# A change to a kernel

A Trainium2 kernel in Tile for eight cores. Each change is traced through the code before it is run; then its result is given, and at the end why.

## The inputs

From the reference program:

~~~python
D_MODEL = 1024
BATCH = 1
SEQ = 1024
DEPTH = 2
HEAD_DIM = 64
N_A_LAYERS = DEPTH // 2
N_B_LAYERS = DEPTH - N_A_LAYERS
MEM_LEN = 256
MEM_HEADS = 4
MEM_W = MEM_HEADS * HEAD_DIM
CONV_W = D_MODEL - MEM_W
CONV_K = 31
NSA_HEADS = (D_MODEL - MEM_W) // HEAD_DIM
NSA_W = NSA_HEADS * HEAD_DIM
NSA_KV_GROUPS = 2
HEADS_PER_GROUP = NSA_HEADS // NSA_KV_GROUPS
CMP_L = 32
CMP_STRIDE = 16
CMP_HID = 256
SEL_L = 64
N_SEL = 16
WIN = 512
Q_BLOCK = 128
D_FF = 4 * D_MODEL
KV_W = 6 * NSA_KV_GROUPS * HEAD_DIM
A_IN_W = 2 * CONV_W + MEM_W
B_IN_W = NSA_W + MEM_W + 3 * NSA_HEADS
kernel_name = 'yoco_conformer_nsa_hybrid'
~~~

The reference program's inputs, by name, type and shape, before any split over the cores:

~~~text
x: bfloat16 [1, 1024, 1024]
mem: bfloat16 [1, 256, 1024]
norm_mix_g: bfloat16 [2, 1024]
norm_mlp_g: bfloat16 [2, 1024]
mem_norm_g: bfloat16 [1024]
w_mem_kv: bfloat16 [2, 1024, 512]
mem_q_norm_g: bfloat16 [2, 64]
mem_k_norm_g: bfloat16 [2, 64]
w_out: bfloat16 [2, 1024, 1024]
w_mlp_in: bfloat16 [2, 1024, 4096]
w_mlp_out: bfloat16 [2, 4096, 1024]
a_w_in: bfloat16 [1, 1024, 1792]
a_b_glu: bfloat16 [1, 1536]
a_dw: bfloat16 [1, 31, 768]
a_dw_b: bfloat16 [1, 768]
a_ln_g: bfloat16 [1, 768]
a_ln_b: bfloat16 [1, 768]
b_w_in: bfloat16 [1, 1024, 1060]
b_gate_b: bfloat16 [1, 36]
b_q_norm_g: bfloat16 [1, 64]
kv_norm_g: bfloat16 [1024]
w_kv: bfloat16 [1024, 768]
k_norm_g: bfloat16 [3, 64]
cmp_pe_k: bfloat16 [32, 64]
cmp_pe_v: bfloat16 [32, 64]
cmp_w1_k: bfloat16 [2048, 256]
cmp_w2_k: bfloat16 [256, 64]
cmp_w1_v: bfloat16 [2048, 256]
cmp_w2_v: bfloat16 [256, 64]
~~~

## The kernel

This version passes the check below. Parts that the changes do not touch are left out, as marked.

~~~python
import numpy as np
import ml_dtypes
from concourse import mybir
import concourse.bass as bass
F32 = mybir.dt.float32
BF = mybir.dt.bfloat16
F16 = mybir.dt.float16
I32 = mybir.dt.int32
AF = mybir.ActivationFunctionType
ALU = mybir.AluOpType
AX = mybir.AxisListType
ALL = [list(range(8))]
NEG = -1.0e30
# ... lines 14 to 16 left out
def _tables():
# ... lines 18 to 23 left out
    cm = np.where((n[None, :] * 16 + 31 <= t[:, None]) & (n[None, :] < 63), 0.0, NEG)
    cm = cm.reshape(8, 128, 64)
# ... lines 26 to 42 left out
def kernel(tc, ins, outs):
    nc = tc.nc
    V, S, G, T = nc.vector, nc.scalar, nc.gpsimd, nc.tensor
# ... lines 46 to 53 left out
    with es:
        cp = es.enter_context(tc.sbuf_pool(name="cp", bufs=1))
        wk = es.enter_context(tc.sbuf_pool(name="wk", bufs=1))
        pp = es.enter_context(tc.psum_pool(name="pp", bufs=1))
        def big(shape=(128, 2, 512), dt=F32, name="pbig"):
            return pp.tile(list(shape), dt, tag="big", bufs=2, name=name)
        def small(shape=(128, 512), dt=F32, name="psm"):
            return pp.tile(list(shape), dt, tag="sm", bufs=3, name=name)
        def outp(shape=(128, 6, 65), dt=F32, name="po"):
            return pp.tile(list(shape), dt, tag="po", bufs=1, name=name)
# ... lines 64 to 70 left out
        def drain(*gens):
            for g in gens:
                for _ in g:
                    pass
        def weave(main, side, rate):
            acc = 0.0
            for _ in main:
                acc += rate
                while acc >= 1.0:
                    acc -= 1.0
                    next(side, None)
        x = ins["x"]
        dma = nc.sync.dma_start
        dw_rows = wk.tile([31, 768], BF, tag="q16", name="dw_rows")
# ... lines 85 to 93 left out
        id16, ones16, par16 = hb[:, 0:128], hb[:, 128:256], hb[:, 256:384]
        xm = cp.tile([128, 1024], BF, tag="xm", name="xm")
        dma(out=xm[:], in_=x[0, bass.ds(pid * 128, 128), :])
        xh = cp.tile([32, 1024], BF, tag="mixT", name="xh")
# ... lines 98 to 109 left out
        dgs = [slot([128, 31, 128], BF, f"dg{j}") for j in range(6)]
        for dg in dgs:
            V.memset(dg[0:1, 0, 0:1], 0.0)
        fl = cp.tile([128, 8], F32, name="fl")
# ... lines 114 to 123 left out
        awq = cp.tile([128, 8, 256], BF, tag="r4", bufs=3, name="awq")
        dma(out=awq[:], in_=a_w[:, :, 1536:1792])
        memx = cp.tile([128, 2, 1024], BF, tag="r4", bufs=3, name="memx")
# ... lines 127 to 132 left out
        wmk = []
        def load_wmk(l):
            w = slot([128, 8, 512], BF, f"wmk{l}")
            dma(out=w[:], in_=ins["w_mem_kv"][l, :, :].rearrange("(k p) n -> p k n", p=128))
            wmk.append(w)
        load_wmk(0)
        aw = []
        for i in range(3):
            w = slot([128, 8, 2, 256], BF, f"aw{i}")
            for b in range(2):
                dma(out=w[:, :, b, :], in_=a_w[:, :, b * 768 + i * 256 : b * 768 + (i + 1) * 256])
            aw.append(w)
        gate = [None]
        def touch(w):
            if gate[0] is not None:
                G.tensor_copy(w[0:1, 0, 0:1], gate[0])
        def load_wout(l):
            v = ins["w_out"][l, :, :].rearrange("(k p) n -> p k n", p=128)
            us = []
            for i in range(2):
                w = ring([128, 4, 1024], f"wo{l}_{i}")
# ... lines 154 to 156 left out
                us.append(w)
            return us
        def load_mlp(l):
            vi = ins["w_mlp_in"][l, :, :].rearrange("(k p) n -> p k n", p=128)
            vo = ins["w_mlp_out"][l, :, :].rearrange("(f p) n -> p f n", p=128)
            wi, wo = [], []
            for i in range(8):
# ... lines 164 to 171 stand in the diff
                wo.append(w)
            return wi, wo
        wo0 = load_wout(0)
        mlp0 = load_mlp(0)
        mhalf = cp.tile([128, 1], F32, name="mhalf")
        V.memset(mhalf[:], -0.5)
        def rsqrt(dst, src, eps):
            p, n = src.shape
            if n > 8:
                ve = wk.tile([128, n], F32, tag="rq_v", name="ve")
                V.tensor_scalar(out=ve[0:p, :], in0=src, scalar1=eps, scalar2=None, op0=ALU.add)
# ... lines 183 to 187 left out
                for it in range(2):
                    V.tensor_tensor(out=t[0:p, :], in0=y, in1=y, op=ALU.mult)
                    V.scalar_tensor_tensor(out=t[0:p, :], in0=t[0:p, :], scalar=-0.5, in1=ve[0:p, :], op0=ALU.mult, op1=ALU.mult)
                    V.scalar_tensor_tensor(out=(dst if it == 1 else y), in0=t[0:p, :], scalar=1.5, in1=y, op0=ALU.add, op1=ALU.mult)
                return
            ve = wk.tile([128, 16], F32, tag="ve", bufs=2, name="ve")
            V.tensor_scalar(out=ve[0:p, 0:n], in0=src, scalar1=eps, scalar2=None, op0=ALU.add)
            G.tensor_tensor(out=dst, in0=ve[0:p, 0:n], in1=mhalf[0:p, :].to_broadcast([p, n]), op=ALU.pow)
        def sumsq(src, dst):
            p, n = src.shape
# ... lines 198 to 204 stand in the diff
            return wk.tile([128, 4], F32, tag="ss", bufs=4, name="ss")
        def norm_split(src, rs, g):
            h32 = cp.tile([128, 1024], F32, tag="xres", bufs=2, name="h32")
            V.scalar_tensor_tensor(out=h32[:], in0=src, scalar=rs[:, :], in1=g[:, :], op0=ALU.mult, op1=ALU.mult)
            hi = wk.tile([128, 1024], F16, tag="h16", bufs=2, name="hi")
            S.copy(hi[:], h32[:])
# ... lines 211 to 227 stand in the diff
            if gap is None and out_lo is None:
                V.tensor_tensor(out=view(out3), in0=src3, in1=view(rb), op=ALU.mult)
                yield
                return
            tmp = wk.tile([128, 4, 64], F32, tag="htmp", bufs=2, name="htmp")
            V.tensor_tensor(out=tmp[:, 0:nh, :], in0=src3, in1=rb, op=ALU.mult)
            if gap is not None:
                gbc = gap.unsqueeze(1).to_broadcast([128, nh, 64])
                dst = out3 if out_lo is None else tmp[:, 0:nh, :]
                V.tensor_tensor(out=dst, in0=tmp[:, 0:nh, :], in1=gbc, op=ALU.mult)
            if out_lo is not None:
                V.tensor_copy(out3, tmp[:, 0:nh, :])
                V.tensor_tensor(out=out_lo, in0=tmp[:, 0:nh, :], in1=out3, op=ALU.subtract)
            yield
        def normed(xin, rs):
            xn = wk.tile([128, 1024], F16, tag="h16", bufs=2, name="xn")
            V.tensor_scalar(out=xn[:, 0:512], in0=xin[:, 0:512], scalar1=rs[:], scalar2=None, op0=ALU.mult)
            S.activation(xn[:, 512:1024], xin[:, 512:1024], AF.Copy, scale=rs[:])
            pts = []
            for b in range(2):
                pt = small([128, 4, 128], F16, "ptn")
# ... lines 249 to 256 left out
        def transpose8(h, p):
            pt = small([128, 8, 128], F16, "ptr")
# ... lines 259 to 261 left out
        km0 = cp.tile([128, 4, 256], F16, tag="km", name="km0")
        vm0 = cp.tile([128, 2, 4, 65], F16, tag="vm", name="vm0")
# ... lines 264 to 271 left out
        V.tensor_scalar(out=dwT[:], in0=dwt[:, :, 0:31], scalar1=0.5, scalar2=None, op0=ALU.mult)
# ... lines 273 to 287 left out
        bd = [build(0, V, 8), build(1, V, 8), build(2, S, 8), build(3, G, 8), build(4, G, 8), build(5, V, 8)]
# ... lines 289 to 299 left out
        V.scalar_tensor_tensor(out=h_h[0:32, :], in0=xh[:], scalar=rs_h[0:32, :], in1=gb["mix0"][0:32, :], op0=ALU.mult, op1=ALU.mult)
        hT = cp.tile([128, 8, 160], F16, tag="hTt", bufs=2, name="hT")
        hTl = cp.tile([128, 8, 128], F16, tag="hTt", bufs=2, name="hTl")
        pt = transpose8(h_m, 128)
        V.tensor_copy(hT[:, 0:4, 32:160], pt[:, 0:4, :])
        S.copy(hT[:, 4:8, 32:160], pt[:, 4:8, :])
        pt = transpose8(h_h, 32)
        V.tensor_copy(hT[:, :, 0:32], pt[:, :, 0:32])
        next(bd[2])
        drain(bd[0])
        pvt = small([128, 256], BF, "pvt")
# ... lines 311 to 313 left out
        pv = cp.tile([128, 30], F32, name="pv")
        V.tensor_copy(pv[:], pvt[:, 0:30])
# ... lines 316 to 319 left out
        V.tensor_scalar(out=gk[:, 0:3], in0=gk[:, 0:3], scalar1=gk[:, 3:4], scalar2=0.125, op0=ALU.mult, op1=ALU.mult)
        bgh = cp.tile([128, 6], F32, name="bgh")
        V.tensor_scalar(out=bgh[:], in0=pv[:, 6:12], scalar1=0.5, scalar2=None, op0=ALU.mult)
        lnp = cp.tile([128, 12], F32, name="lnp")
        V.tensor_scalar(out=lnp[:], in0=pv[:, 18:30], scalar1=0.5, scalar2=None, op0=ALU.mult)
        mixT = cp.tile([128, 8, 128], F16, tag="mixT", name="mixT0")
# ... lines 326 to 331 stand in the diff
        rs_a = []
        for a in range(2):
            sumsq(memx[:, a, :], sa_[:, a : a + 1])
            rs_a.append(rms_of(sa_[:, a : a + 1]))
        pt = transpose8(h_ml, 128)
        S.copy(hTl[:], pt[:])
        pair = [norm_split(memx[:, a, :], rs_a[a], gb["mem"]) for a in range(2)]
        for i, dst in enumerate((memT, memTl)):
            for a in range(2):
                pt = transpose8(pair[a][i], 128)
# ... lines 342 to 347 stand in the diff
                    T.matmul(pq[:], hTl[:, k, :], awq[:, k, :], start=False, stop=(k == 7))
                qm0 = wk.tile([128, 4, 2, 64], F16, tag="qm0", name="qm0")
                drain(headnorm(pq[:].rearrange("p (h d) -> p h d", h=4), 4, None, qm0[:, :, 0, :], qm0[:, :, 1, :]))
        next(bd[3])
        next(bd[3])
# ... lines 353 to 355 left out
        wkvB = cp.tile([128, 8, 256], BF, tag="r4", bufs=3, name="wkvB")
        wbs = [slot([128, 8, 512], BF, f"wb{i}") for i in range(2)]
        wbg = cp.tile([128, 8, 36], BF, name="wbg")
        dma(out=wkvA[:], in_=kvv[:, :, 256:768])
        dma(out=wkvB[:], in_=kvv[:, :, 0:256])
        for i in range(2):
            dma(out=wbs[i][:], in_=bwv[:, :, i * 512 : (i + 1) * 512])
        dma(out=wbg[:], in_=bwv[:, :, 1024:1060])
        gateb = cp.tile([128, 36], BF, name="gateb")
# ... lines 365 to 370 stand in the diff
            dma(out=w[:], in_=ins["cmp_w1_" + nm_][:, :].rearrange("(k p) n -> p k n", p=128))
            w1.append(w)
            w = cp.tile([128, 2, 64], BF, name="w2" + nm_)
            dma(out=w[:], in_=ins["cmp_w2_" + nm_][:, :].rearrange("(k p) n -> p k n", p=128))
            w2.append(w)
        pe_rows = cp.tile([16, 2, 128], BF, name="pe_rows")
        for i, nm_ in enumerate(("k", "v")):
            dma(out=pe_rows[:, i, :], in_=ins["cmp_pe_" + nm_][:, :].rearrange("(a b) d -> a (b d)", b=2))
        Kmem, Vmem = [], []
        def mem_kv0():
            pms = []
            for a in range(2):
                asl = slice(a * 128, (a + 1) * 128)
                pm = small([128, 512], F32, "pm")
                for k in range(8):
                    T.matmul(pm[:], memT[:, k, asl], wmk[0][:, k, :], start=(k == 0), stop=False, skip_group_check=True)
                for k in range(8):
                    T.matmul(pm[:, 0:256], memTl[:, k, asl], wmk[0][:, k, 0:256], start=False, stop=(k == 7), skip_group_check=True)
                S.copy(vm0[:, a, :, 0:64], pm[:, 256:512].rearrange("p (h d) -> p h d", h=4))
                kn = wk.tile([128, 4, 3, 64], F16, tag="kn0", bufs=1, name="kn0")
                hn = headnorm(pm[:, 0:256].rearrange("p (h d) -> p h d", h=4), 4, gm[:, 0, :], kn[:, :, 0, :], kn[:, :, 2, :])
                next(hn)
                yield
                drain(hn)
                V.tensor_copy(kn[:, :, 1, :], kn[:, :, 0, :])
                yield
                pk = small([128, 2, 4, 128], F16, "pk")
                for h in range(4):
                    T.transpose(pk[:, 0, h, :], kn[:, h, 0:2, :].rearrange("p a d -> p (a d)"), id16)
                    T.transpose(pk[0:64, 1, h, :], kn[:, h, 2, :], id16)
                V.tensor_copy(kd0[:, :, asl], pk[:, 0, :, :])
                S.copy(km0[0:64, :, asl], pk[0:64, 1, :, :])
                yield
            Kmem.append((kd0, km0))
            Vmem.append(vm0)
# ... lines 406 to 432 stand in the diff
        def query_copy(qt, h0, nh):
            qa = wk.tile([128, 6, 128], F16, tag="qa", bufs=2, name="qa")
            G.tensor_copy(qa[:, 0:nh, :], qt[:, h0 : h0 + nh, :])
            return qa
        def with_max(qa, nh, m):
            nm = wk.tile([128, 6], F16, tag="nm", bufs=3, name="nm")
            V.tensor_scalar(out=nm[:, 0:nh], in0=m[:, 0:nh], scalar1=PAD, scalar2=-1.0, op0=ALU.max, op1=ALU.mult)
            per = (nh + 1) // 2
            for b in range(2):
                pr = small([128, 512], F32, "pr")
                for i in range(per):
# ... lines 444 to 451 stand in the diff
                mk = mask_of(kt)
                for b in range(2):
                    o = st[0:np_, b, 0 : per * 128]
                    k_of(kt, b, o, qa, mk is None)
                    if mk is not None:
                        T.matmul(o, idb[0:np_, 0:np_], mk.unsqueeze(1).to_broadcast([np_, per, 128]), start=False, stop=True)
                pt = wk.tile([128, 2, 384], F16, tag="pt", bufs=3, name="pt")
                S.activation(pt[0:np_, :, 0 : per * 128], st[0:np_, :, 0 : per * 128], AF.Exp)
                pts.append(pt)
            def values(kt):
                for h in range(nh):
                    T.matmul(
                        po[:, h, :],
                        pts[kt][0:np_, h // per, (h % per) * 128 : (h % per + 1) * 128],
                        v_of(kt, h),
                        start=(kt == 0 and h == 0),
                        stop=(kt == tiles - 1),
                        skip_group_check=True,
                    )
            scores(0)
            yield
            for kt in range(1, tiles):
                scores(kt)
                yield
                values(kt - 1)
                yield
            values(tiles - 1)
            done(po)
            yield
# ... lines 481 to 485 left out
        def mem_attention(l, qts, out3):
            pairs = list(zip(Kmem[l], qts))
            last = len(pairs) - 1
            m = wk.tile([128, 6], F32, tag="m6", bufs=3, name="m6")
            for b in range(2):
                pm = small([128, 2, 256], F32, "pms")
                for h in range(2):
                    for i, (kt_, q) in enumerate(pairs):
                        T.matmul(pm[:, h, :], q[:, 2 * b + h, :], kt_[:, 2 * b + h, :], start=(i == 0), stop=(i == last))
                V.tensor_reduce(out=m[:, 2 * b : 2 * b + 2], in_=pm[:], axis=AX.X, op=ALU.max)
            qa = query_copy(qts[-1], 0, 4)
            yield
            per = with_max(qa, 4, m)
            yield
            pairs[-1] = (Kmem[l][-1], qa)
            def k_of(kt, b, o, qa, stop):
                for h in range(2):
                    for i, (kt_, q) in enumerate(pairs):
                        T.matmul(o[:, h * 128 : (h + 1) * 128], kt_[:, 2 * b + h, kt * 128 : (kt + 1) * 128], q[:, 2 * b + h, :], start=(i == 0), stop=(i == last))
            def done(po):
                rc = recip_sum(po, 4)
                V.tensor_tensor(out=out3, in0=po[:, 0:4, 0:64], in1=rc[:, 0:4].unsqueeze(2).to_broadcast([128, 4, 64]), op=ALU.mult)
            yield from weighted(4, qa, per, 2, k_of, lambda kt, h: Vmem[l][:, kt, h, :], lambda kt: None, 128, done)
        def mem_branch0():
            yield from mem_kv0()
            pqt = small([128, 4, 128], F16, "pqt0")
            for h in range(4):
                T.transpose(pqt[:, h, :], qm0[:, h, :, :].rearrange("p a d -> p (a d)"), id16)
# ... lines 514 to 517 left out
            S.copy(qth[0:64, :, :], pqt[0:64, :, :])
            yield
            mo = wk.tile([128, 4, 64], F16, tag="kk", name="mo")
            yield from mem_attention(0, (qt0, qth), mo[:])
            ptm = small([128, 2, 128], F16, "ptm")
            for i in range(2):
# ... lines 524 to 553 stand in the diff
        proj(2)
        next(mb)
        proj(3)
        next(bd[3])
        drain(bd[2])
        drain(bd[1])
        proj(4)
        proj(5)
# ... lines 562 to 591 stand in the diff
        rsqrt(rl[:], mv_[:, 1:2], 1e-5)
        nb = wk.tile([128, 1], F32, tag="nb", name="nb")
        V.scalar_tensor_tensor(out=nb[:], in0=mv_[:, 0:1], scalar=-1.0, in1=rl[:], op0=ALU.mult, op1=ALU.mult)
        yn = wk.tile([128, 768], F16, tag="h16", bufs=2, name="yn")
        V.tensor_scalar(out=yn[:, 0:384], in0=pcf[:, 0:384], scalar1=mv_[:, 0:1], scalar2=rl[:], op0=ALU.subtract, op1=ALU.mult)
# ... lines 597 to 610 stand in the diff
            px = big((128, 2, 512), F32, "px")
            for b in range(2):
                for n, k in enumerate(order):
                    T.matmul(px[:, b, :], mixT[:, k, :], wo[k // 4][:, k % 4, b * 512 : (b + 1) * 512], start=(n == 0), stop=(n == 7))
                cs = slice(b * 512, (b + 1) * 512)
                V.tensor_tensor(out=xo[:, cs], in0=px[:, b, :], in1=xin[:, cs], op=ALU.add)
                sumsq(xo[:, cs], ss[:, b : b + 1])
            V.tensor_tensor(out=ss[:, 0:1], in0=ss[:, 0:1], in1=ss[:, 1:2], op=ALU.add)
            return xo, rms_of(ss[:, 0:1])
        x1, rs_1 = out_proj(mixT, wo0, xm[:], "x1", (6, 7, 0, 1, 2, 3, 4, 5))
        def mlp(l, xin, rs, g, wi, wo, finish, between=None):
            hm = cp.tile([128, 8, 128], F16, tag="hTt", bufs=2, name="hm")
            with_gain(normed(xin, rs), hm, g)
            hid = cp.tile([128, 32, 128], F16, tag="hk", name=f"hid{l}")
            for u in range(8):
                ph = small([128, 4, 128], F32, "ph")
# ... lines 627 to 630 left out
                S.activation(r_[:], ph[:], AF.Relu)
                V.tensor_tensor(out=hid[:, 4 * u : 4 * u + 4, :], in0=r_[:], in1=r_[:], op=ALU.mult)
# ... lines 633 to 641 left out
        def fin0(c, px):
            cs = slice(c * 256, (c + 1) * 256)
            V.tensor_tensor(out=x2[:, cs], in0=px[:], in1=x1[:, cs], op=ALU.add)
            sumsq(x2[:, cs], s2_[:, c : c + 1])
        qtm1 = cp.tile([128, 4, 128], F16, tag="qtm", name="qtm1")
        qt1 = cp.tile([128, 12, 128], F16, tag="qt1", name="qt1")
        Kgs = [slot([64, 15, 256], F16, f"Kg{i}") for i in range(2)]
        Vg = slot([128, 15, 256], F16, "Vg")
        Vs = cp.tile([128, 8, 2, 65], F16, tag="v2", name="Vs")
        Vw = cp.tile([128, 5, 2, 65], F16, name="Vw")
        Vc = cp.tile([64, 2, 65], F16, name="Vc")
        Kc = cp.tile([128, 2, 64], F16, name="Kc")
        def fills():
            for t in (qtm1, qt1):
# ... lines 656 to 659 left out
            G.memset(Vw[:, :, :, 64:65], 1.0)
            G.memset(Vc[:, :, 64:65], 1.0)
            G.memset(Kc[64:128, :, :], 0.0)
# ... lines 663 to 672 stand in the diff
        s2s = sum_tile()
        V.tensor_reduce(out=s2s[:, 0:1], in_=s2_[:], axis=AX.X, op=ALU.add)
        rs_x = rms_of(s2s[:, 0:1])
        hkT = cp.tile([128, 8, 128], F16, tag="hTt", bufs=2, name="hkT")
        hqT = cp.tile([128, 8, 128], F16, tag="hTt", bufs=2, name="hqT")
        pts = normed(x2[:], rs_x)
        with_gain(pts, hkT, gT[:, 2, :])
        with_gain(pts, hqT, gT[:, 3, :])
        pkv = small([128, 512], F32, "pkv")
        for k in range(8):
            T.matmul(pkv[:], hkT[:, k, :], wkvA[:, k, :], start=(k == 0), stop=(k == 7))
        kk = wk.tile([128, 4, 64], F16, tag="kk", name="kk")
        hn = headnorm(pkv[:].rearrange("p (a b d) -> p a b d", a=2, d=64)[:, :, 0:2, :], 4, None, kk[:])
# ... lines 686 to 705 stand in the diff
                T.matmul(pcs[64 * p : 64 * p + 64, i, :], csend0[:, i * 64 : (i + 1) * 64], par16[:, p * 64 : (p + 1) * 64], start=True, stop=True)
        csend = wk.tile([128, 4, 64], F16, tag="vsend", bufs=3, name="csend")
        V.tensor_copy(csend[:], pcs[:])
        def allgather(dst, src, pat="R p f -> S p R f", sizes=None):
# ... lines 710 to 713 left out
        Cg = cp.tile([128, 8, 256], F16, tag="r4", bufs=3, name="Cg")
        allgather(Kgs[0][:, 7:15, :], ksend[:, 0:2, :].rearrange("p i t -> p (i t)"))
        allgather(Kgs[1][:, 7:15, :], ksend[:, 2:4, :].rearrange("p i t -> p (i t)"))
# ... lines 717 to 736 stand in the diff
                T.transpose(pt[0:64, h, :], q16[:, c0 + h, :], id16)
# ... lines 738 to 747 stand in the diff
        def value_window(dst, c0, off, n):
            for g in range(2):
                V.tensor_copy(dst[:, :, g, 0:64], Vg[:, bass.ds(dv + off, n), c0 + g * 64 : c0 + (g + 1) * 64])
        acc = cp.tile([128, 12, 64], F32, tag="c3", name="acc")
        def combine(po, g, br, first):
            rc = recip_sum(po, 6)
            V.tensor_tensor(out=rc[:, 0:6], in0=rc[:, 0:6], in1=gates[:, g * 6 : g * 6 + 6, br], op=ALU.mult)
            dst = acc[:, g * 6 : g * 6 + 6, :]
            bc = rc[:, 0:6].unsqueeze(2).to_broadcast([128, 6, 64])
            if first:
                V.tensor_tensor(out=dst, in0=po[:, :, 0:64], in1=bc, op=ALU.mult)
            else:
                tmp = wk.tile([128, 6, 64], F32, tag="ctmp", bufs=1, name="ctmp")
                V.tensor_tensor(out=tmp[:], in0=po[:, :, 0:64], in1=bc, op=ALU.mult)
                G.tensor_tensor(out=dst, in0=dst, in1=tmp[:], op=ALU.add)
        class Branch:
            def __init__(self, br, g, nk, koff, kidx, mask, v_of, mask_of, first):
                self.__dict__.update(locals())
                self.m2 = wk.tile([128, 6, 2], F32, tag="m12", bufs=3, name="m2")
            def maxima(self):
                half = self.nk // 2
                for h in range(6):
                    for i in range(2):
                        o = i * half
                        pf = small([128, 512], F32, "ps1")
                        ms_ = [(c - o, mk) for c, mk in self.mask if o <= c < o + half]
                        T.matmul(pf[:, 0:half], qt1[:, self.g * 6 + h, :], Ka[:, self.kidx, self.koff + o : self.koff + o + half], start=True, stop=not ms_, skip_group_check=True)
                        for i_, (c, mk) in enumerate(ms_):
                            T.matmul(pf[:, c : c + 128], idb, mk, start=False, stop=(i_ + 1 == len(ms_)), skip_group_check=True)
                        V.tensor_reduce(out=self.m2[:, h, i : i + 1], in_=pf[:, 0:half], axis=AX.X, op=ALU.max)
                        yield
            def prepare(self):
                self.qa = query_copy(qt1, self.g * 6, 6)
            def shift(self):
                m = wk.tile([128, 6], F32, tag="m6", bufs=3, name="m6")
                V.tensor_reduce(out=m[:], in_=self.m2[:], axis=AX.X, op=ALU.max)
                self.per = with_max(self.qa, 6, m)
            def apply(self):
                def k_of(kt, b, o, qa, stop):
                    T.matmul(o, Ka[:, self.kidx, self.koff + kt * 128 : self.koff + (kt + 1) * 128], qa[:, b * 3 : b * 3 + 3, :], start=True, stop=stop)
                yield from weighted(6, self.qa, self.per, self.nk // 128, k_of, self.v_of, self.mask_of, 128, lambda po: combine(po, self.g, self.br, self.first))
        slc = [Branch(1, g, 1024, 0, g, ((896, caus),), lambda kt, h, g=g: Vs[:, kt, g, :], lambda kt: causT if kt == 7 else None, True) for g in range(2)]
        win = [Branch(2, g, 640, 384, 2 + g, ((0, far), (512, caus)), lambda kt, h, g=g: Vw[:, kt, g, :], lambda kt: {0: farT, 4: causT}.get(kt), False) for g in range(2)]
        def compress():
# ... lines 792 to 796 left out
            C2 = cp.tile([128, 4, 520], F16, tag="r4", bufs=3, name="C2")
# ... lines 798 to 802 left out
            uu2 = cp.tile([128, 2, 4, 128], F32, tag="r4", bufs=3, name="uu2")
# ... lines 804 to 837 left out
            yield
            pkt = small([128, 128], F16, "pkt")
            T.transpose(pkt[0:64, :], kc16[:, 0, :], id16)
            V.tensor_scalar(out=Kc[0:64, :, :], in0=pkt[0:64, :].rearrange("p (g n) -> p g n", g=2), scalar1=gk[:, 0:1], scalar2=None, op0=ALU.mult)
            yield
        class Compressed:
            def __init__(self, g):
                self.g = g
            def maxima(self):
                g = self.g
                self.m = wk.tile([128, 6], F32, tag="m6", bufs=3, name="m6")
                ps = small([128, 6, 64], F32, "psc")
                T.matmul(ps[:], idb, pc_t[:, 0:64].unsqueeze(1).to_broadcast([128, 6, 64]), start=True, stop=False, skip_group_check=True)
                for h in range(6):
                    T.matmul(ps[:, h, :], qt1[:, g * 6 + h, :], Kc[:, g, :], start=False, stop=(h == 5), skip_group_check=True)
                V.tensor_reduce(out=self.m[:], in_=ps[:], axis=AX.X, op=ALU.max)
                yield
            def prepare(self):
                self.qa = query_copy(qt1, self.g * 6, 6)
            def shift(self):
                with_max(self.qa, 6, self.m)
            def apply(self):
# ... lines 860 to 909 stand in the diff
        V.tensor_copy(mixT1[:, 0:4, :], pt[:, 0:4, :])
        S.copy(mixT1[:, 4:8, :], pt[:, 4:8, :])
        x3, rs_3 = out_proj(mixT1, wo1, x2[:], "x3", range(8))
        out_v = outs[0][0, :, :].rearrange("(r t) d -> t r d", r=8)
        def fin1(c, px):
            cs = slice(c * 256, (c + 1) * 256)
            ob = wk.tile([128, 256], BF, tag="vsend", bufs=3, name="ob")
            V.tensor_tensor(out=ob[:], in0=px[:], in1=x3[:, cs], op=ALU.add)
            fin = cp.tile([128, 8, 256], BF, tag="r4", bufs=3, name="fin")
# ... lines 919 to 921 left out
~~~

## The check

Each version is built for the chip and then run in the instruction-level simulator with its race detector on. The run must end, and the outputs must be finite and agree with the reference within bounds. A version can fail by a data race, a semaphore race, a deadlock, NaN or inf, wrong values, a read of memory that it has not written, or a refusal by the build. The simulator fills memory that was never written with NaN and refuses most reads of bytes that still belong to an earlier tile. Tile gives a tile its slot at its first write; tiles of one tag take their slots in the order in which the code first writes them, while other ready work may be reordered; a deadlock over slots is found when the kernel is built.

## Change 1, to the kernel above

~~~diff
--- before.py
+++ after.py
@@ -164,8 +164,6 @@
                 w = ring([128, 8, 512], f"wi{l}_{i}")
                 dma(out=w[:], in_=vi[:, :, i * 512 : (i + 1) * 512])
                 wi.append(w)
-            if l == 0:
-                load_wmk(1)
             for i in range(8):
                 w = ring([128, 16, 256], f"wp{l}_{i}")
                 dma(out=w[:], in_=vo[:, (i % 2) * 16 : (i % 2 + 1) * 16, (i // 2) * 256 : (i // 2 + 1) * 256])
@@ -198,7 +196,7 @@
             jk = wk.tile([128, 1024], BF, tag="junk", bufs=2, name="jk")
             S.activation(jk[0:p, 0:n], src, AF.Square, scale=0.03125, accum_out=dst)
         def rms_of(ss):
-            rs = wk.tile([128, 1], F32, tag="rs", bufs=6, name="rs")
+            rs = wk.tile([128, 1], F32, tag="rs", bufs=4, name="rs")
             rsqrt(rs[0 : ss.shape[0], :], ss, 1e-6)
             return rs
         def sum_tile(n=1):
@@ -211,17 +209,15 @@
             lo = wk.tile([128, 1024], F16, tag="junk", bufs=2, name="lo")
             G.tensor_tensor(out=lo[:], in0=h32[:], in1=hi[:], op=ALU.subtract)
             return hi, lo
-        def headnorm(src3, nh, gap, out3, out_lo=None):
+        def headnorm(src3, nh, gap, out3, out_lo=None, sq=None):
             fold = len(src3.shape) == 4
             view = (lambda t: t.rearrange("p (a b) d -> p a b d", a=src3.shape[1])) if fold else (lambda t: t)
-            if nh > 4:
-                sq = cp.tile([128, 16, 64], F32, tag="r4", bufs=3, name="hsq16")
-            else:
+            if sq is None:
                 sq = wk.tile([128, 4, 64], F32, tag="hsq", bufs=2, name="hsq")
             S.activation(view(sq[:, 0:nh, :]), src3, AF.Square, scale=0.125)
             ss = wk.tile([128, 16], F32, tag="hss", bufs=2, name="hss")
             V.tensor_reduce(out=ss[:, 0:nh], in_=sq[:, 0:nh, :], axis=AX.X, op=ALU.add)
-            rs = wk.tile([128, 16], F32, tag="hrs", bufs=2, name="hrs")
+            rs = wk.tile([128, 16], F32, tag="hrs", bufs=4, name="hrs")
             rsqrt(rs[:, 0:nh], ss[:, 0:nh], 1e-6)
             yield
             rb = rs[:, 0:nh].unsqueeze(2).to_broadcast([128, nh, 64])
@@ -326,6 +322,26 @@
         gm = cp.tile([128, 2, 64], F32, name="gm")
         V.tensor_tensor(out=gm[:], in0=gh[:, 0:4:2, :], in1=gh[:, 1:4:2, :], op=ALU.mult)
         V.tensor_scalar(out=gm[:], in0=gm[:], scalar1=0.125, scalar2=None, op0=ALU.mult)
+        vT = cp.tile([128, 6, 160], F16, tag="v2", name="vT")
+        pcv = big((128, 2, 512), F32, "pcv")
+        pcf = pcv[:].rearrange("p a b -> p (a b)")
+        bst = wk.tile([128, 3, 6], F32, tag="bst", name="bst")
+        def proj(j):
+            ub = small([128, 2, 160], F32, "ub")
+            for b in range(2):
+                for k in range(8):
+                    T.matmul(ub[:, b, :], aw[j // 2][:, k, b, (j % 2) * 128 : (j % 2 + 1) * 128], hT[:, k, :], start=(b == 0 and k == 0), stop=(k == 7), skip_group_check=True)
+            ua = wk.tile([128, 160], F16, tag="ua", bufs=2, name="ua")
+            S.activation(ua[:], ub[:, 0, :], AF.Identity, bias=pv[:, j : j + 1])
+            th = wk.tile([128, 160], F32, tag="th", bufs=2, name="th")
+            S.activation(th[:], ub[:, 1, :], AF.Tanh, bias=bgh[:, j : j + 1], scale=0.5)
+            V.scalar_tensor_tensor(out=vT[:, j, :], in0=th[:], scalar=1.0, in1=ua[:], op0=ALU.add, op1=ALU.mult)
+            V.tensor_scalar(out=vT[:, j, 0:32], in0=vT[:, j, 0:32], scalar1=fl[:, 0:1], scalar2=None, op0=ALU.mult)
+        def conv(j):
+            for k in range(31):
+                T.matmul(pcf[:, j * 128 : (j + 1) * 128], vT[:, j, 2 + k : 130 + k], dgs[j][:, k, :], start=False, stop=(k == 30 and j in (3, 5)), skip_group_check=True)
+            if j % 2 == 1:
+                V.bn_stats(out=bst[:, j // 2, :], in_=pcf[:, (j - 1) * 128 : (j + 1) * 128])
         memT = cp.tile([128, 8, 256], F16, tag="r4", bufs=3, name="memT")
         memTl = cp.tile([128, 8, 256], F16, tag="r4", bufs=3, name="memTl")
         sa_ = sum_tile()
@@ -342,6 +358,8 @@
                 V.tensor_copy(dst[:, 0:4, a * 128 : (a + 1) * 128], pt[:, 0:4, :])
                 S.copy(dst[:, 4:8, a * 128 : (a + 1) * 128], pt[:, 4:8, :])
             if i == 0:
+                proj(0)
+                proj(1)
                 pq = small([128, 256], F32, "pq")
                 for k in range(8):
                     T.matmul(pq[:], hT[:, k, 32:160], awq[:, k, :], start=(k == 0), stop=False)
@@ -365,6 +383,7 @@
         dma(out=gateb[:], in_=ins["b_gate_b"][0, :].partition_broadcast(128))
         pc_t = cp.tile([128, 192], BF, name="pc_t")
         dma(out=pc_t[:], in_=d_pc[bass.ds(pid, 1), :, :].rearrange("o p f -> (o p) f"))
+        load_wmk(1)
         w1, w2 = [], []
         for nm_ in ("k", "v"):
             w = slot([128, 16, 256], BF, "w1" + nm_)
@@ -406,27 +425,27 @@
         def mem_kv1():
             km = cp.tile([128, 4, 256], F16, tag="km", name="km1")
             vm = cp.tile([128, 2, 4, 65], F16, tag="vm", name="vm1")
+            kn = wk.tile([128, 2, 4, 64], F16, tag="kn", bufs=1, name="kn")
+            pm = big((128, 2, 512), F32, "pm1")
+            for a in range(2):
+                for k in range(8):
+                    T.matmul(pm[:, a, :], memT[:, k, a * 128 : (a + 1) * 128], wmk[1][:, k, :], start=(k == 0), stop=(k == 7))
+            yield
             G.memset(km[64:128, :, :], 0.0)
             G.memset(km[64:65, :, :], 1.0)
             G.memset(vm[:, :, :, 64:65], 1.0)
-            kn = wk.tile([128, 2, 4, 64], F16, tag="kn", bufs=1, name="kn")
-            hn = []
-            for a in range(2):
-                pm = small([128, 512], F32, "pm")
-                for k in range(8):
-                    T.matmul(pm[:], memT[:, k, a * 128 : (a + 1) * 128], wmk[1][:, k, :], start=(k == 0), stop=(k == 7))
-                S.copy(vm[:, a, :, 0:64], pm[:, 256:512].rearrange("p (h d) -> p h d", h=4))
-                g = headnorm(pm[:, 0:256].rearrange("p (h d) -> p h d", h=4), 4, gm[:, 1, :], kn[:, a, :, :])
+            S.copy(vm[:, :, :, 0:64], pm[:, :, 256:512].rearrange("p a (h d) -> p a h d", h=4))
+            hn = [headnorm(pm[:, a, 0:256].rearrange("p (h d) -> p h d", h=4), 4, gm[:, 1, :], kn[:, a, :, :]) for a in range(2)]
+            for g in hn:
                 next(g)
-                hn.append(g)
-                yield
+            yield
             drain(*hn)
             yield
             for a in range(2):
                 pk = small([128, 4, 128], F16, "pk")
                 for h in range(4):
                     T.transpose(pk[0:64, h, :], kn[:, a, h, :], id16)
-                V.tensor_copy(km[0:64, :, a * 128 : (a + 1) * 128], pk[0:64, :, :])
+                S.copy(km[0:64, :, a * 128 : (a + 1) * 128], pk[0:64, :, :])
             Kmem.append((km,))
             Vmem.append(vm)
             yield
@@ -444,8 +463,8 @@
                     T.matmul(pr[64:65, i * 128 : (i + 1) * 128], nm[:, b * per + i : b * per + i + 1], id16, start=True, stop=True)
                 S.copy(qa[64:65, b * per : (b + 1) * per, :].rearrange("p h q -> p (h q)"), pr[64:65, 0 : per * 128])
             return per
-        def weighted(nh, qa, per, tiles, k_of, v_of, mask_of, np_, done):
-            po = outp()
+        def weighted(nh, qa, per, tiles, k_of, v_of, mask_of, np_, done, out=outp):
+            po = out()
             pts = []
             def scores(kt):
                 st = big((128, 2, 512), F32, "st")
@@ -524,30 +543,8 @@
                 T.transpose(ptm[:, i, :], mo[:, 2 * i : 2 * i + 2, :].rearrange("p h d -> p (h d)"), id16)
             V.tensor_copy(mixT[:, 6:8, :], ptm[:])
             yield
-        vT = cp.tile([128, 6, 160], F16, tag="v2", name="vT")
-        pcv = big((128, 2, 512), F32, "pcv")
-        pcf = pcv[:].rearrange("p a b -> p (a b)")
-        bst = wk.tile([128, 3, 6], F32, tag="bst", name="bst")
-        def proj(j):
-            ub = small([128, 2, 160], F32, "ub")
-            for b in range(2):
-                for k in range(8):
-                    T.matmul(ub[:, b, :], aw[j // 2][:, k, b, (j % 2) * 128 : (j % 2 + 1) * 128], hT[:, k, :], start=(b == 0 and k == 0), stop=(k == 7), skip_group_check=True)
-            ua = wk.tile([128, 160], F16, tag="ua", bufs=2, name="ua")
-            S.activation(ua[:], ub[:, 0, :], AF.Identity, bias=pv[:, j : j + 1])
-            th = wk.tile([128, 160], F32, tag="th", bufs=2, name="th")
-            S.activation(th[:], ub[:, 1, :], AF.Tanh, bias=bgh[:, j : j + 1], scale=0.5)
-            V.scalar_tensor_tensor(out=vT[:, j, :], in0=th[:], scalar=1.0, in1=ua[:], op0=ALU.add, op1=ALU.mult)
-            V.tensor_scalar(out=vT[:, j, 0:32], in0=vT[:, j, 0:32], scalar1=fl[:, 0:1], scalar2=None, op0=ALU.mult)
-        def conv(j):
-            for k in range(31):
-                T.matmul(pcf[:, j * 128 : (j + 1) * 128], vT[:, j, 2 + k : 130 + k], dgs[j][:, k, :], start=False, stop=(k == 30 and j in (3, 5)), skip_group_check=True)
-            if j % 2 == 1:
-                V.bn_stats(out=bst[:, j // 2, :], in_=pcf[:, (j - 1) * 128 : (j + 1) * 128])
         mb = mem_branch0()
         next(bd[1])
-        proj(0)
-        proj(1)
         next(bd[2])
         next(bd[1])
         next(mb)
@@ -562,30 +559,29 @@
         next(bd[4])
         for b, (c0, c1) in enumerate(((0, 512), (512, 768))):
             T.matmul(pcf[:, c0:c1], onesb[0:1, :], dwb[:, c0:c1], start=True, stop=False, skip_group_check=True)
-        next(mb)
-        next(mb)
-        next(bd[4])
         conv(0)
+        next(mb)
         next(mb)
         next(bd[4])
         next(bd[5])
         conv(1)
         next(mb)
+        next(bd[4])
         next(bd[5])
         next(mb)
         next(bd[4])
         conv(2)
         next(mb)
         next(bd[5])
+        next(bd[5])
         next(mb)
         conv(3)
         next(mb)
-        next(bd[5])
-        next(mb)
         next(mb)
         conv(4)
+        next(mb)
+        conv(5)
         drain(mb)
-        conv(5)
         mv_ = wk.tile([128, 2], F32, tag="mv", name="mv_")
         V.bn_aggr(out=mv_[:], in_=bst[:].rearrange("p a b -> p (a b)"))
         rl = wk.tile([128, 1], F32, tag="rl", name="rl")
@@ -597,14 +593,15 @@
         S.activation(yn[:, 384:768], pcf[:, 384:768], AF.Identity, bias=nb[:], scale=rl[:])
         yy = wk.tile([128, 6, 128], F16, tag="yy", bufs=1, name="yy")
         ty = wk.tile([128, 6, 128], F16, tag="ty", bufs=1, name="ty")
-        for i in range(2):
-            pyt = small([128, 3, 128], F16, "pyt")
-            for j in range(3 * i, 3 * i + 3):
-                T.transpose(pyt[:, j % 3, :], yn[:, j * 128 : (j + 1) * 128], id16)
-                S.activation(ty[:, j, :], pyt[:, j % 3, :], AF.Tanh, bias=lnp[:, 6 + j : 7 + j], scale=lnp[:, j : j + 1])
-                V.tensor_scalar(out=yy[:, j, :], in0=pyt[:, j % 3, :], scalar1=lnp[:, j : j + 1], scalar2=lnp[:, 6 + j : 7 + j], op0=ALU.mult, op1=ALU.add)
-            sl = slice(3 * i, 3 * i + 3)
-            V.scalar_tensor_tensor(out=mixT[:, sl, :], in0=ty[:, sl, :], scalar=1.0, in1=yy[:, sl, :], op0=ALU.add, op1=ALU.mult)
+        pyt = small([128, 6, 128], F16, "pyt")
+        for j in range(6):
+            T.transpose(pyt[:, j, :], yn[:, j * 128 : (j + 1) * 128], id16)
+        for j in range(6):
+            S.activation(ty[:, j, :], pyt[:, j, :], AF.Tanh, bias=lnp[:, 6 + j : 7 + j], scale=lnp[:, j : j + 1])
+            V.tensor_scalar(out=yy[:, j, :], in0=pyt[:, j, :], scalar1=lnp[:, j : j + 1], scalar2=lnp[:, 6 + j : 7 + j], op0=ALU.mult, op1=ALU.add)
+            if j % 3 == 2:
+                sl = slice(j - 2, j + 1)
+                V.scalar_tensor_tensor(out=mixT[:, sl, :], in0=ty[:, sl, :], scalar=1.0, in1=yy[:, sl, :], op0=ALU.add, op1=ALU.mult)
         def out_proj(mixT, wo, xin, name, order):
             xo = cp.tile([128, 1024], F32, tag="xres", bufs=2, name=name)
             ss = sum_tile()
@@ -663,10 +660,11 @@
             G.memset(Kc[64:65, :, :], 1.0)
         def between0():
             fills()
-            drain(mem_kv1())
             for t in Kgs + [Vg]:
                 G.memset(t[:, 0:7, :], 0.0)
         mlp(0, x1[:], rs_1, gT[:, 0, :], mlp0[0], mlp0[1], fin0, between0)
+        mk1 = mem_kv1()
+        next(mk1)
         Ka = cp.tile([128, 4, 1024], F16, tag="hk", name="Ka")
         for i in range(4):
             dma(out=Ka[64:128, i, :], in_=d_kr[bass.ds(pid, 1), :, :].rearrange("o p f -> (o p) f"))
@@ -686,20 +684,30 @@
         drain(hn)
         vsend = wk.tile([128, 256], F16, tag="vsend", bufs=3, name="vsend")
         S.copy(vsend[:].rearrange("p (a d) -> p a d", a=2), pkv[:].rearrange("p (a b d) -> p a b d", a=2, b=2)[:, :, 1, :])
-        pkc_ = small([128, 256], F32, "pkc_")
-        for k in range(8):
-            T.matmul(pkc_[:], hkT[:, k, :], wkvB[:, k, :], start=(k == 0), stop=(k == 7))
-        csend0 = wk.tile([128, 256], F16, tag="vsend", bufs=3, name="csend0")
-        S.copy(csend0[:], pkc_[:])
-        pu = big((128, 2, 512), F32, "pu")
+        pu = [small([128, 512], F32, f"pu{b}") for b in range(2)]
+        q16 = wk.tile([128, 16, 64], F16, tag="q16", name="q16")
+        hsq = cp.tile([128, 2, 8, 64], F32, tag="r4", bufs=3, name="hsq8")
+        hq = []
+        def q_proj(b):
+            for k in range(8):
+                T.matmul(pu[b][:], hqT[:, k, :], wbs[b][:, k, :], start=(k == 0), stop=(k == 7))
+            g = headnorm(pu[b][:].rearrange("p (h d) -> p h d", d=64), 8, None, q16[:, 8 * b : 8 * b + 8, :], None, hsq[:, b, :, :])
+            next(g)
+            hq.append(g)
+        q_proj(0)
         pk = small([128, 4, 128], F16, "pk1")
         for i in range(4):
             T.transpose(pk[0:64, i, :], kk[:, i, :], id16)
         ksend = wk.tile([64, 4, 128], F16, tag="ksend", name="ksend")
         for i in range(2):
             V.tensor_scalar(out=ksend[:, 2 * i : 2 * i + 2, :], in0=pk[0:64, 2 * i : 2 * i + 2, :], scalar1=gk[:, 1 + i : 2 + i], scalar2=None, op0=ALU.mult)
+        drain(hq[0])
+        q_proj(1)
+        pkc_ = small([128, 256], F32, "pkc_")
         for k in range(8):
-            T.matmul(pu[:, 0, :], hqT[:, k, :], wbs[0][:, k, :], start=(k == 0), stop=(k == 7))
+            T.matmul(pkc_[:], hkT[:, k, :], wkvB[:, k, :], start=(k == 0), stop=(k == 7))
+        csend0 = wk.tile([128, 256], F16, tag="vsend", bufs=3, name="csend0")
+        S.copy(csend0[:], pkc_[:])
         pcs = small([128, 4, 64], F32, "pcs")
         for i in range(4):
             for p in range(2):
@@ -717,20 +725,16 @@
         allgather(Vg[:, 7:15, :], vsend[:])
         allgather(Cg[:], csend[:].rearrange("p i t -> p (i t)"))
         gate[0] = Cg[0:1, 0, 0:1]
-        for k in range(8):
-            T.matmul(pu[:, 1, :], hqT[:, k, :], wbs[1][:, k, :], start=(k == 0), stop=(k == 7))
         pg = small([128, 36], F32, "pg")
         for k in range(8):
             T.matmul(pg[:], hqT[:, k, :], wbg[:, k, :], start=(k == 0), stop=(k == 7))
-        u3 = pu[:].rearrange("p a (h d) -> p (a h) d", d=64)
-        q16 = wk.tile([128, 16, 64], F16, tag="q16", name="q16")
-        drain(headnorm(u3, 16, None, q16[:]))
+        drain(hq[1])
         gates = cp.tile([128, 12, 3], F32, name="gates")
         gf = gates[:].rearrange("p h b -> p (h b)")
         V.tensor_tensor(out=gf, in0=pg[:], in1=gateb[:], op=ALU.add)
         S.activation(gf, gf, AF.Tanh, scale=0.5)
         V.tensor_scalar(out=gf, in0=gf, scalar1=1.0, scalar2=0.5, op0=ALU.add, op1=ALU.mult)
-        for c0 in (12, 0, 6):
+        for c0 in (0, 6, 12):
             n = 4 if c0 == 12 else 6
             pt = small([128, 8, 128], F16, "pqt")
             for h in range(n):
@@ -738,10 +742,9 @@
             if c0 == 12:
                 S.copy(qtm1[0:64, :, :], pt[0:64, 0:4, :])
             else:
-                (V.tensor_copy if c0 == 0 else S.copy)(qt1[0:64, c0 : c0 + n, :], pt[0:64, 0:n, :])
+                V.tensor_copy(qt1[0:64, c0 : c0 + 3, :], pt[0:64, 0:3, :])
+                S.copy(qt1[0:64, c0 + 3 : c0 + 6, :], pt[0:64, 3:6, :])
         mix1 = cp.tile([128, 1024], F16, tag="xm", name="mix1")
-        ma1 = mem_attention(1, (qtm1,), mix1[:, 768:1024].rearrange("p (h d) -> p h d", h=4))
-        next(ma1)
         dv = V.partition_id()
         def key_window(i):
             V.tensor_copy(Ka[0:64, i, :].rearrange("p (r t) -> p r t", t=128), Kgs[i // 2][:, bass.ds(dv, 8), (i % 2) * 128 : (i % 2 + 1) * 128])
@@ -860,50 +863,93 @@
                 def k_of(kt, b, o, qa, stop):
                     T.matmul(o, Kc[:, self.g, :], qa[:, b * 3 : b * 3 + 3, :], start=True, stop=stop)
                 yield from weighted(6, self.qa, 3, 1, k_of, lambda kt, h: Vc[:, self.g, :], lambda kt: pc_t[0:64, 64:192], 64, lambda po: combine(po, self.g, 0, False))
+        class Memory:
+            def __init__(self):
+                self.ma = mem_attention(1, (qtm1,), mix1[:, 768:1024].rearrange("p (h d) -> p h d", h=4))
+            def maxima(self):
+                next(self.ma)
+                yield
+            def prepare(self):
+                pass
+            def shift(self):
+                next(self.ma)
+            def apply(self):
+                return self.ma
+        cmps = [Compressed(g) for g in range(2)]
+        cm = compress()
         key_window(0)
         slc[0].prepare()
-        next(ma1)
-        weave(slc[0].maxima(), ma1, 0.5)
-        drain(ma1)
+        next(mk1)
+        next(cm)
+        def alternate(a, b, n=1):
+            for _ in a:
+                for _ in range(n):
+                    next(b, None)
+                yield
+        drain(alternate(slc[0].maxima(), cm, 2))
         slc[0].shift()
-        key_window(1)
+        key_window(2)
         value_window(Vs, 0, 0, 8)
+        value_window(Vw, 128, 3, 5)
         wo1 = load_wout(1)
         mlp1 = load_mlp(1)
-        slc[1].prepare()
-        cm = compress()
-        side = slc[1].maxima()
-        weave(slc[0].apply(), side, 0.8)
-        drain(side)
-        slc[1].shift()
-        key_window(2)
-        key_window(3)
-        value_window(Vw, 128, 3, 5)
-        win[0].prepare()
-        next(cm)
-        def alternate(a, b):
-            for _ in a:
-                next(b, None)
-                yield
-        side = alternate(win[0].maxima(), cm)
-        weave(slc[1].apply(), side, 0.8)
-        drain(side)
-        win[0].shift()
-        win[1].prepare()
-        side = alternate(win[1].maxima(), cm)
-        weave(win[0].apply(), side, 1.3)
-        drain(side)
-        win[1].shift()
-        weave(win[1].apply(), cm, 1.0)
-        drain(cm)
-        cmps = [Compressed(g) for g in range(2)]
-        drain(cmps[0].maxima(), cmps[1].maxima())
-        for c in cmps:
-            c.prepare()
-        for c in cmps:
-            c.shift()
-        for c in cmps:
-            drain(c.apply())
+        def chain(*gens):
+            for g in gens:
+                yield from g
+        def run(stages, sides):
+            first = stages[0].apply()
+            next(first)
+            for i, st in enumerate(stages):
+                main = first
+                rate, gens = sides[i]
+                side = chain(*gens)
+                nxt = stages[i + 1] if i + 1 < len(stages) else None
+                if nxt is not None:
+                    nxt.prepare()
+                acc, left, ready = 0.0, True, False
+                steps = iter(main)
+                pending = st.steps - 2
+                for _ in range(pending):
+                    next(steps, None)
+                    acc += rate
+                    while left and acc >= 1.0:
+                        acc -= 1.0
+                        if next(side, StopIteration) is StopIteration:
+                            left = False
+                    if not left and nxt is not None and not ready:
+                        nxt.shift()
+                        ready = True
+                drain(side)
+                if nxt is not None:
+                    if not ready:
+                        nxt.shift()
+                    first = nxt.apply()
+                    next(first)
+                drain(steps)
+        mem1 = Memory()
+        for st, n in ((slc[0], 16), (slc[1], 16), (win[0], 10), (win[1], 10), (cmps[0], 2), (cmps[1], 2), (mem1, 4)):
+            st.steps = n
+        def finish_memory():
+            next(mk1)
+            yield
+            drain(mk1)
+            yield
+        def windows(*ks):
+            for k in ks:
+                key_window(k)
+            yield
+        run(
+            [slc[0], win[0], mem1, cmps[0], slc[1], cmps[1], win[1]],
+            [
+                (1.3, [win[0].maxima(), finish_memory(), cm]),
+                (1.9, [mem1.maxima(), windows(1), slc[1].maxima()]),
+                (1.0, [cmps[0].maxima(), cm]),
+                (1.0, []),
+                (1.2, [cmps[1].maxima(), windows(3), win[1].maxima()]),
+                (1.0, []),
+                (1.0, []),
+            ],
+        )
         V.tensor_copy(mix1[:, 0:768], acc[:].rearrange("p h d -> p (h d)"))
         mixT1 = cp.tile([128, 8, 128], F16, tag="mixT", name="mixT1")
         pt = transpose8(mix1, 128)
~~~

### Trace

1. The diff, in order.
   - `load_mlp`: drops `load_wmk(1)`, which reappears after `pc_t`. This changes the order of the `slot` tiles.
   - `rs` goes from 6 to 4 buffers and `hrs` from 2 to 4. `headnorm` takes `sq` as an argument.
   - `vT`, `pcv`, `bst`, `proj` and `conv` are defined earlier, and `proj(0)`, `proj(1)` run inside the memory loop.
   - `mem_kv1`: one `big` tile `pm1`, with new yields. It starts after `mlp(0)`.
   - `weighted` gains `out=outp`.
   - The conv section reorders `next(mb)`, `next(bd[4])` and `next(bd[5])`, and `drain(mb)` follows `conv(5)`.
   - `pyt` becomes one [128, 6, 128] tile.
   - The query projection uses two `sm` tiles `pu[b]` and `hsq8` in tag `r4`.
   - The query transposes are reordered, and their copies are split between V and S.
   - `Memory`, `alternate(n)`, `chain` and `run` replace the weave sequence.

2. Early `proj`. Does it read anything not yet written? It reads `aw`, `hT`, `pv`, `bgh` and `fl`, all made above the new place. `vT` (tag `v2`) is first written here, and `Vs` takes that tag much later. `ub` takes an `sm` slot after the `pt` copies and before `pq`, so no slot is held in a circle. `pcv` gets its slot only at its first write, the bias matmul after `proj(5)`, so defining it earlier holds no bank.

3. Diagonal builds. In the reordered section `bd[4]` is advanced four times before (one ahead of the bias, then three) and four times after; `bd[5]` four times in both. All four of `bd[4]` precede `conv(4)`, and all four of `bd[5]` now precede `conv(3)`. No tap is lost. The `mb` advances differ, but `drain(mb)` ends the generator before `out_proj` reads `mixT[:, 6:8]`. While `pcv` holds one `big` slot, each `st` uses the other; `Exp` reads it and frees it.

4. `pyt`: 6·128·2 = 1536 bytes, inside a 2048-byte bank. The runs are 128 halves, even and aligned. The Trainium skill's PSUM page says a 2-byte transpose overwrites and never accumulates, so six in one bank do not disturb each other's data. `j = 2` gives columns 0:3 and `j = 5` gives 3:6 of `mixT`, which is complete.

5. Does moving `wmk1` starve `Kgs` and `Vg`, first written in `between0` before `mem_kv1` has read `wmk1`? `slot` itself is left out. Ten `slot` tiles are filled up front (six dg, `wmk0`, three aw). By `mlp(0)` all ten have had their last read. Among the successors are wkvA, wb0, wb1, wmk1, w1k, w1v, Kg0, Kg1 and Vg, nine 8 KiB-class tiles. Nine live at once fit even in ten places, so likely nothing printed waits on `mk1`.

6. `r4`, three slots of about 4 KiB. `memT` is now read until the first `next(mk1)`, directly after `mlp(0)`. `wkvB` is read at `pkc_`, later than before. `hsq8` is 2·8·64·4 = 4096 bytes. `memTl` ended in `mem_kv0`, so `hsq8` finds a place. `memT` has ended before `Cg` is first written, and `wkvB` ends at `pkc_`. `C2` and `uu2` then take the remaining places, since `hsq8` ends at its two reductions. `gate` keeps `Cg` alive through the `touch` copies, one slot as before.

7. Query path. `q_proj(0)`: `pu[0]`, `nh = 8`; `src3` has three dims, so `view` is the identity. `rsqrt` tests `n > 8`; 8 takes the GpSimd `pow` branch, whose operands are all SBUF. `hq[0]` is drained before `q_proj(1)`. `pu[1]` then stays while `pkc_`, `pcs` and `pg` pass through. Even if `pg` needs `pu[1]`'s slot, the multiplication in `drain(hq[1])` does not depend on `pg`. `q16` columns 0:8 and 8:16 are both written before the transposes. The V and S copies of `pt` share a bank; Tile serializes two engines on one bank.

8. `pm1`. It occupies a `big` slot from after `mlp(0)` until `finish_memory`. Could `st` tiles and `pm1` lock? `slc[0].apply()` uses one `st` at a time from the other slot. The remaining reads of `pm1` are headnorm multiplications on V needing only `hrs` and `gm`, and they take no `st` as an operand. `S.copy(vm[:, :, :, 0:64], ...)` has partition plus three free dims, within the 4-D layout. `hrs` at 4 covers the two suspended generators plus others in between.

9. `run`. `weighted` yields 2·tiles: 16, 10, 2, and 4 for memory, matching `steps`. One step is taken early and `steps - 2` in the loop; the last is `values(tiles - 1)` and `done`. First trip: `slc[0]` makes 14 steps, its sides being `win[0].maxima`, `finish_memory` and `cm`; they are complete by `drain(side)`. Next: `mem1.maxima` calls `next(self.ma)`, whose `Kmem[1]` is read lazily, after `finish_memory` appended it. `mem1.shift` runs `with_max`, and `apply` returns the generator at `scores(0)`. For `cmps`, pending is 0. Last: `win[1]` has no successor and is drained.

10. Is a successor's `po` written too soon, with one `po` buffer? Its `values(0)` comes only after `drain(steps)` ended the former `done(po)`. `qa` with 2 buffers: prepared in order slc0, win0, mem1, cmp0, slc1, cmp1, win1, each when its second predecessor is drained. `m12` with 3: slc0 ends before win1 is first written. `m6` never has more than three live.

11. Order of accumulation and windows. Group 0: slc (first), win, cmp. Group 1: slc (first), cmp, win. Each `first` write precedes the adds. `key_window(2)` precedes `win[0].maxima`, `windows(1)` precedes `slc[1].maxima`, `windows(3)` precedes `win[1].maxima`. `Kc` is complete, since stage 0 exhausts `cm`, before `cmps[0].maxima`. The float `acc` in `run` is local and does not touch the tile in `combine`.

12. `rs` at 4: `rs_a` needs two at once, and the two earlier statistics make four. Later ones live singly.

13. Forecast. No printed line gives a fault. The riskiest access is `pm1`, held in PSUM across interleaved work; it closes through `drain(*hn)`, whose V reads take no `st` as an operand. The remaining doubt lies in left-out lines of `compress`, `slot` and `ring`. A pass is expected.

Verdict before the run: it passes the check (chance of passing: 81 in 100).

### Result

The version passed the check.

## Why change 1 passed

A near version deadlocked:

~~~text
concourse.bass_interp.DeadlockException: Deadlock detected!
Tile hrs_1955 (needed by I-1958, InstTensorTensor from kernel.py::193) is waiting for a slot of tag 'hrs' (without tag= or offset=, a tile's tag is its name) of pool 'wk' (bufs=2); all of that tag's slots are held by hrs_1729, hrs_1737.
If the tiles on a line above must be live at the same time, raise bufs= for their tag or give some of them another tag.
Core 0, ins I-1963, InstTensorTensor from kernel.py::225 deadlocked waiting for instruction I-1958, InstTensorTensor from kernel.py::193 to complete in instruction I-1963
[cut]
~~~

From that version to this one:

~~~diff
--- before.py
+++ after.py
@@ -197,5 +197,5 @@
             S.activation(jk[0:p, 0:n], src, AF.Square, scale=0.03125, accum_out=dst)
         def rms_of(ss):
-            rs = wk.tile([128, 1], F32, tag="rs", bufs=6, name="rs")
+            rs = wk.tile([128, 1], F32, tag="rs", bufs=4, name="rs")
             rsqrt(rs[0 : ss.shape[0], :], ss, 1e-6)
             return rs
@@ -218,5 +218,5 @@
             ss = wk.tile([128, 16], F32, tag="hss", bufs=2, name="hss")
             V.tensor_reduce(out=ss[:, 0:nh], in_=sq[:, 0:nh, :], axis=AX.X, op=ALU.add)
-            rs = wk.tile([128, 16], F32, tag="hrs", bufs=2, name="hrs")
+            rs = wk.tile([128, 16], F32, tag="hrs", bufs=4, name="hrs")
             rsqrt(rs[:, 0:nh], ss[:, 0:nh], 1e-6)
             yield
~~~

The easiest place to break is tag `hrs`. `headnorm` writes its `rs` tile before its first yield and reads it again through `rb` afterwards, so a suspended generator keeps a slot. The changed `mem_kv1` starts two: `for g in hn: next(g)`, then yields. In the new order the second `next(mk1)` leaves both suspended. `drain(alternate(slc[0].maxima(), cm, 2))` then advances `cm` up to 24 times, and only `finish_memory`, a side of the first stage in `run`, drains them.

The near version had `bufs=2`. Its message says `hrs_1955` found both slots held by `hrs_1729` and `hrs_1737`, and that I-1963 waited on I-1958. The holders are likely the two `mem_kv1` tiles. The asker is likely a `headnorm` with no gain inside `compress`, whose lines are left out. The only lines that differ between the versions are the two `bufs=` values. Raising `hrs` to 4 lets the third tile in while two are held.

The rule comes from the message: tiles of one tag that must live together need that many slots. Lowering `rs` from 6 to 4 is in the same edit and also passed. A deadlock found by Tile yields no program, so nothing reached a chip.

The trace in hindsight. The forecast was right. Step 8 decided it: "`hrs` at 4 covers the two suspended generators plus others in between". It did not name the third user, and step 13 ranked `pm1` as the riskiest access instead of `hrs`. Step 8 is false in "needing only `hrs` and `gm`": the multiplication reading `pm1` writes `tmp`, so it needs an `htmp` slot (two buffers), and `gm` enters only in the next operation. Its argument that those reads take no `st` as an operand would not by itself exclude the near version's deadlock; four buffers do. Steps 5, 6 and 12 rest partly on left-out lines (`slot`, the `r4` users, the first statistics). The pass settles those doubts for this build.

To carry over. When generators that suspend with a live tile are interleaved in a new order, count per tag how many are suspended at once, plus any other call of the same helper in between, against `bufs`. Here `hrs` needed more than two.
